# A change to a kernel

A Trainium2 kernel in Tile. Each change is traced through the code before it is run; then its result is given, and at the end why.

## The inputs

From the reference program:

~~~python
D_MODEL = 1024
BATCH = 1
SEQ = 512
DEPTH = 1
D_CONV = D_MODEL // 2
CONV_WIDTH = 31
GROUP_DIM = 64
N_HEADS = 8
N_KV_HEADS = 2
HEAD_DIM = 64
D_ATTN = N_HEADS * HEAD_DIM
D_KV = N_KV_HEADS * HEAD_DIM
WINDOW = 128
BLOCK = 128
D_IN = 2 * D_CONV + D_ATTN + 2 * D_KV
N_GROUPS = 4
EXPERTS_PER_GROUP = 8
N_EXPERTS = N_GROUPS * EXPERTS_PER_GROUP
TOP_K = 2
D_EXPERT = D_MODEL // 4
ALPHA = (2.0 * DEPTH) ** 0.25
BETA = (8.0 * DEPTH) ** -0.25
EPS = 1e-5
NEG_INF = -1e30
kernel_name = "hymba_conformer_swa_sink_hmoe_deepnorm_adaln"
_drawn_inputs = setup_inputs
def setup_inputs(seed: int = 0) -> dict:
    key = jax.random.key(seed)
    ks = jax.random.split(key, 32)
    L, D = DEPTH, D_MODEL
    nrm = lambda k, shp, s: jax.random.normal(k, shp, jnp.float32) * s
    col_scale = jnp.concatenate([
        jnp.full((2 * D_CONV,), BETA), jnp.ones((D_ATTN + D_KV,)), jnp.full((D_KV,), BETA)])
    return {
        "x": nrm(ks[0], (BATCH, SEQ, D), 1.0),
        "c": nrm(ks[1], (BATCH, D), 1.0),
        "w_ada": nrm(ks[2], (L, D, 6 * D), 0.5 * D ** -0.5),
        "b_ada": nrm(ks[3], (L, 6 * D), 0.02),
        "w_in": nrm(ks[4], (L, D, D_IN), D ** -0.5) * col_scale,
        "b_in": nrm(ks[5], (L, D_IN), 0.02),
        "conv_w": nrm(ks[6], (L, CONV_WIDTH, D_CONV), CONV_WIDTH ** -0.5),
        "conv_b": nrm(ks[7], (L, D_CONV), 0.02),
        "conv_ln_g": 1.0 + nrm(ks[8], (L, D_CONV), 0.02),
        "conv_ln_b": nrm(ks[9], (L, D_CONV), 0.02),
        "conv_out_g": 1.0 + nrm(ks[10], (L, D_CONV), 0.02),
        "sinks": nrm(ks[11], (L, N_HEADS), 0.5),
        "attn_out_g": 1.0 + nrm(ks[12], (L, D_ATTN), 0.02),
        "w_out": nrm(ks[13], (L, D_CONV + D_ATTN, D), (D_CONV + D_ATTN) ** -0.5 * BETA),
        "b_out": nrm(ks[14], (L, D), 0.02),
        "ln1_g": 1.0 + nrm(ks[15], (L, D), 0.02),
        "ln1_b": nrm(ks[16], (L, D), 0.02),
        "w_router_group": nrm(ks[17], (L, D, N_GROUPS), D ** -0.5),
        "b_router_group": nrm(ks[18], (L, N_GROUPS), 0.01),
        "w_router_expert": nrm(ks[19], (L, D, N_EXPERTS), D ** -0.5),
        "b_router_expert": nrm(ks[20], (L, N_EXPERTS), 0.01),
        "w_gate": nrm(ks[21], (L, N_EXPERTS, D, D_EXPERT), D ** -0.5 * BETA),
        "w_up": nrm(ks[22], (L, N_EXPERTS, D, D_EXPERT), D ** -0.5 * BETA),
        "w_down": nrm(ks[23], (L, N_EXPERTS, D_EXPERT, D), D_EXPERT ** -0.5 * BETA),
        "ln2_g": 1.0 + nrm(ks[24], (L, D), 0.02),
        "ln2_b": nrm(ks[25], (L, D), 0.02),
    }
def setup_inputs(seed=0):
    import zlib
    import numpy as np
    out = dict(_drawn_inputs(seed))
    spreads = {}
    factors = {'b_ada': 4.806,
     'b_in': 5.545,
     'conv_b': 7.882,
     'conv_ln_g': 8.0,
     'conv_ln_b': 8.0,
     'conv_out_g': 8.0,
     'sinks': 8.0,
     'attn_out_g': 8.0,
     'b_out': 8.0,
     'ln1_g': 2.848,
     'ln1_b': 2.85,
     'w_router_group': 4.556,
     'b_router_group': 8.0,
     'w_router_expert': 4.519,
     'b_router_expert': 8.0,
     'w_gate': 4.15,
     'w_up': 3.991,
     'w_down': 4.012,
     'ln2_g': 2.859,
     'ln2_b': 2.806}
    for name, (base, spread) in spreads.items():
        noise = np.random.default_rng([zlib.crc32(name.encode()), seed]).standard_normal(out[name].shape)
        drawn = base * np.exp(spread * noise) if base else spread * noise
        out[name] = __import__('jax').numpy.asarray(drawn.astype(out[name].dtype))
    for name, factor in factors.items():
        out[name] = (out[name] * factor).astype(out[name].dtype)
    return out
~~~

## The kernel

This version passes the check below. Parts that the changes do not touch are left out, as marked.

~~~python
from contextlib import ExitStack
import concourse.bass as bass
import concourse.tile as tile
from concourse import mybir
from concourse.masks import make_identity
from concourse._compat import with_exitstack
F32 = mybir.dt.float32
F32R = mybir.dt.float32r
BF = mybir.dt.bfloat16
I32 = mybir.dt.int32
U32 = mybir.dt.uint32
AF = mybir.ActivationFunctionType
ALU = mybir.AluOpType
ET = mybir.EngineType
AX = mybir.AxisListType
P = 128
SEQ = 512
D = 1024
NB = 4
KD = 8
NE = 32
FE = 256
DC = 512
TAPS = 31
ALPHA = 2.0 ** 0.25
EPS = 1e-5
BIGN = -1e30
NOSLOT = 4096.0
@with_exitstack
def hymba_block(ctx, tc, x, c, w_ada, b_ada, w_in, b_in, conv_w, conv_b, conv_ln_g, conv_ln_b,
# ... lines 31 to 35 left out
    w_gate, w_up, w_down = w_gate[0], w_up[0], w_down[0]
    dbg = dbg or {}
    def pool(name, bufs=1, **kw):
        return ctx.enter_context(tc.tile_pool(name=name, bufs=bufs, **kw))
    cst = pool("cst")
    ringW = pool("ringW", NRW)
# ... lines 42 to 44 left out
    ps = ps1.enter_context(tc.tile_pool(name="ps", bufs=1, space=bass.MemoryType.PSUM))
    mid = ExitStack()
    pm_ = mid.enter_context(tc.tile_pool(name="mid", bufs=1))
    p1 = ExitStack()
    ph = p1.enter_context(tc.tile_pool(name="ph", bufs=1, side="right"))
    pc1 = p1.enter_context(tc.tile_pool(name="cst1", bufs=1, side="right"))
    inp = ExitStack()
    pi = inp.enter_context(tc.tile_pool(name="inp", bufs=1, side="right"))
    def psA(name):
        return ps.tile([P, 512], F32, tag="A", name=name, bufs=4)
    def psB(name):
        return ps.tile([P, 512], F32, tag="B", name=name, bufs=2)
    def pstp(name):
        return ps.tile([P, 512], F32, tag="tp", name=name, bufs=2)
    def w4(name, dt=F32):
        return pr.tile([P, D], dt, tag="w4", name=name, bufs=4)
    def k2(name, dt=F32):
        return ph.tile([P, 512], dt, tag="k2", name=name, bufs=3)
    def bcast(ap, n):
        return bass.AP(tensor=ap.tensor, offset=ap.offset, ap=[[0, n]] + [list(a) for a in ap.ap])
    V, S, T, G = nc.vector, nc.scalar, nc.tensor, nc.gpsimd
    class Ring:
        def __init__(self, pl, n):
            self.pl, self.n, self.todo, self.out, self.end = pl, n, [], 0, 0
        def push(self, key, load):
            self.todo.append((key, load))
            self.pump()
        def pump(self):
            while self.todo and self.out < self.end + self.n:
                key, load = self.todo.pop(0)
                ck[key] = self.pl.tile([P, 2048], F32, tag="ck", name="ck_" + "_".join(map(str, key)))
                load(ck[key])
                self.out += 1
        def done(self, n=1):
            self.end += n
            self.pump()
    ck = {}
    RW, RS = Ring(ringW, NRW), Ring(ringS, NRS)
# ... lines 83 to 85 left out
    xacc = cst.tile([P, NB, D], F32, name="xacc")
# ... lines 87 to 94 left out
    def later_load(dst, src):
        small_loads.append((dst, src))
    def some(n):
        for _ in range(min(n, len(small_loads))):
            nc.sync.dma_start(*small_loads.pop(0))
    def stage_rows(key, src, n):
        r = nrow[0]
        rows[key] = r
        nrow[0] += n
        later_load(stg[r:r + n, :], src)
# ... lines 105 to 117 left out
    bm = pc1.tile([P, 2, 512], F32, tag="bm", name="bm")
# ... lines 119 to 121 left out
    sinkb = pc1.tile([P, 8], F32, name="sinkb")
    later_load(sinkb, bcast(sinks[0], P))
    brb = pc1.tile([P, 40], F32, name="brb")
# ... lines 125 to 127 left out
    wr = pc1.tile([P, KD, 40], F32, name="wr")
# ... lines 129 to 131 left out
    l1g = cst.tile([P, KD], F32, name="l1g")
    later_load(l1g, ln1_g[0].rearrange("(p k) -> p k", k=KD))
    l1b = cst.tile([P, KD], F32, name="l1b")
    later_load(l1b, ln1_b[0].rearrange("(p k) -> p k", k=KD))
    def load_ada0(a, i):
        def go(t):
            src = w_ada[2 * i * P:2 * (i + 1) * P, 0:2048].rearrange("(kk p) (v h n) -> p kk v h n", kk=2, v=2, h=2)
            tv = t.rearrange("p (kk v n) -> p kk v n", kk=2, v=2)
            for kk in range(2):
                nc.sync.dma_start(tv[:, kk], src[:, kk, :, a, :])
        return go
    def load_in(c0, c1=None):
        def go(t):
            tv = t.rearrange("p (k c) -> p k c", k=KD)
            if c1 is None:
                nc.sync.dma_start(tv, w_in[:, c0:c0 + 256].rearrange("(k p) c -> p k c", p=P))
            else:
                for s, c_ in enumerate((c0, c1)):
                    nc.sync.dma_start(tv[:, :, s * P:(s + 1) * P], w_in[:, c_:c_ + P].rearrange("(k p) c -> p k c", p=P))
        return go
    def load_ada(s, k):
        return lambda t: nc.sync.dma_start(t, w_ada[k * P:(k + 1) * P, s * 2048:(s + 1) * 2048])
    for i in range(4):
        RS.push(("a0", 0, i), load_ada0(0, i))
# ... lines 156 to 171 left out
    ident = cst.tile([P, P], F32, name="ident")
    make_identity(nc, ident)
    identb = pc1.tile([P, P], BF, name="identb")
    G.tensor_copy(identb, ident)
    sel = pc1.tile([P, 2], F32, name="sel")
    V.tensor_add(sel, ident[:, 0:64:32], ident[:, 64:128:32])
    bd = pc1.tile([P, P], F32, name="bd")
# ... lines 179 to 181 left out
    on512 = pc1.tile([P, P], F32, name="on512")
    V.memset(on512, 1.0 / DC)
    onesb = cst.tile([P, P], BF, name="onesb")
    V.memset(onesb, 1.0)
    triu = cst.tile([P, P], BF, name="triu")
    G.affine_select(out=triu, in_=onesb, pattern=[[1, P]], compare_op=ALU.is_gt, fill=0.0,
                    base=0, channel_multiplier=-1)
    maskf = k2("maskf")[:, 0:256]
    V.memset(maskf, 0.0)
    G.affine_select(out=maskf[:, 0:128], in_=maskf[:, 0:128], pattern=[[1, P]],
                    compare_op=ALU.is_gt, fill=BIGN, base=0, channel_multiplier=-1)
    G.affine_select(out=maskf[:, 128:256], in_=maskf[:, 128:256], pattern=[[-1, P]],
                    compare_op=ALU.is_ge, fill=BIGN, base=0, channel_multiplier=1)
    maskb = pc1.tile([P, 256], BF, name="maskb")
    G.tensor_copy(maskb, maskf)
    iota1 = cst.tile([P, 512], F32, name="iota1")
    G.iota(iota1, pattern=[[1, 512]], base=0, channel_multiplier=0, allow_small_or_imprecise_dtypes=True)
    iota0 = cst.tile([P, 32], F32, name="iota0")
    G.iota(iota0, pattern=[[1, 32]], base=0, channel_multiplier=0, allow_small_or_imprecise_dtypes=True)
    epst = cst.tile([P, 1], F32, name="epst")
    V.memset(epst, EPS)
    mhalf = cst.tile([P, 1], F32, name="mhalf")
    V.memset(mhalf, -0.5)
    s4 = cst.tile([P, NB, 2, 4], F32, name="s4")
    V.memset(s4, 1.0)
    for k in range(2):
        G.iota(s4[:, :, k, 0], pattern=[[P, NB]], base=1, channel_multiplier=1, allow_small_or_imprecise_dtypes=True)
    tp = pstp("tp_stc")
    T.transpose(tp[:, 0:24], stc, ident[0:24, 0:24])
    colc = pc1.tile([P, 24], F32, name="colc")
    V.tensor_copy(colc, tp[:, 0:24])
    sil = pc1.tile([P, KD], F32, name="sil")
    S.activation(sil, colc[:, 0:KD], AF.Silu)
    crep = pc1.tile([P, KD, 32], F32, name="crep")
    V.tensor_copy(crep, sil[:, :, None].to_broadcast([P, KD, 32]))
    bsc1 = pc1.tile([P, KD], F32, name="bsc1")
    V.tensor_scalar(bsc1, colc[:, 16:24], 1.0, None, op0=ALU.add)
    col = pc1.tile([P, 64], F32, name="col")
    cw = pc1.tile([P, NB, 32], F32, name="cw")
    def C(key, i=0, n=1):
        r = rows[key] + i
        return col[:, r:r + n]
    def columns():
        tp = pstp("tp_stg")
        T.transpose(tp[:, 0:64], stg, ident[0:64, 0:64])
        V.tensor_copy(col, tp[:, 0:64])
        tp = pstp("tp_cw")
        for g in range(4):
            T.transpose(tp[:, g * 32:g * 32 + TAPS], cws[:, g * P:(g + 1) * P], ident[:TAPS, :TAPS])
        V.tensor_copy(cw[:, :, 0:TAPS], tp[:, :P].rearrange("p (g t) -> p g t", t=32)[:, :, 0:TAPS])
    xT = ph.tile([P, KD, SEQ], F32, tag="b16", name="xT", bufs=1)
    def x_t(k):
        tp = pstp("tp_x")
        for b in range(NB):
            T.transpose(tp[:, b * P:(b + 1) * P], xacc[:, b, k * P:(k + 1) * P], ident)
        (V.tensor_copy if k % 2 else S.copy)(xT[:, k, :], tp)
    def ada0(acc, a, i):
        t = ck["a0", a, i].rearrange("p (kk v n) -> p kk v n", kk=2, v=2)
        for kk in range(2):
            for v in range(2):
                j = 2 * kk + v
                T.matmul(acc[j * 32:(j + 1) * 32, :], crep[:, 2 * i + kk, :], t[:, kk, v, :], start=i == 0,
                         stop=i == 3, tile_position=(0, j * 32))
        RS.done()
    sh1 = pc1.tile([P, KD], F32, name="sh1")
    sc1 = pc1.tile([P, KD], F32, name="sc1")
    def finish0(acc, a):
        ms = k2("ms0")
        V.tensor_copy(ms, acc)
        pc = pstp("pc0")[:, 0:8]
        for q in range(4):
            T.matmul(pc[:, 2 * q:2 * q + 2], ms[:, q * P:(q + 1) * P], sel, start=True, stop=True)
        pv = pc.rearrange("p (q v) -> p v q", v=2)
        ks = slice(4 * a, 4 * a + 4)
        V.tensor_add(sc1[:, ks], pv[:, 1, :], bsc1[:, ks])
        V.tensor_add(sh1[:, ks], pv[:, 0, :], colc[:, 8 + 4 * a:12 + 4 * a])
    hh = pi.tile([P, KD, SEQ], F32R, name="hh")
    hl = pi.tile([P, KD, SEQ], F32R, name="hl")
    def h_hi(k):
        S.activation(hh[:, k, :], xT[:, k, :], AF.Identity, bias=sh1[:, k:k + 1], scale=sc1[:, k:k + 1])
    def h_lo(k):
        V.tensor_scalar(xT[:, k, :], xT[:, k, :], sc1[:, k:k + 1], sh1[:, k:k + 1], op0=ALU.mult, op1=ALU.add)
        V.tensor_sub(hl[:, k, :], xT[:, k, :], hh[:, k, :].bitcast(F32))
    vp = pm_.tile([P, 4, 30 + SEQ], F32, name="vp")
    V.memset(vp[:, :, 0:30], 0.0)
    kT = pm_.tile([P, SEQ], F32, name="kT")
    vt = pm_.tile([P, NB, P], F32, name="vt")
    units = []
    def src_u(g, half):
        return lambda: [ck["u", g].rearrange("p (k c) -> p k c", k=KD)[:, :, half * P:(half + 1) * P]]
    def src_q(j):
        return lambda: [ck["q", s].rearrange("p (k c) -> p k c", k=KD)[:, :, j * 64:(j + 1) * 64] for s in range(2)]
    def src_kv(half):
        return lambda: [ck["kv",].rearrange("p (k c) -> p k c", k=KD)[:, :, half * P:(half + 1) * P]]
    def split(u, a):
        srcs = units[u][1]()
        hi, lo = [pi.tile([P, 512], F32R, tag="w2", name=n, bufs=8).rearrange("p (k c) -> p k c", k=4)
                  for n in ("whi", "wlo")]
        w = P // len(srcs)
        for i, src in enumerate(srcs):
            cs = slice(i * w, (i + 1) * w)
            S.activation(hi[:, :, cs], src[:, 4 * a:4 * a + 4, :], AF.Copy)
            V.tensor_sub(lo[:, :, cs], src[:, 4 * a:4 * a + 4, :], hi[:, :, cs].bitcast(F32))
        return hi, lo
    def mm(acc, w, a):
        hi, lo = w
        for i, (l, r) in enumerate(((hi, hh), (lo, hh), (hi, hl))):
            for k in range(4):
                T.matmul(acc, l[:, k, :], r[:, 4 * a + k, :], start=a == 0 and i == 0 and k == 0,
                         stop=a == 1 and i == 2 and k == 3)
    vtaps, ptaps = [], []
    def conv_groups(gs):
        yps = {}
        def v(g, j):
            if j == 0:
                V.tensor_scalar(y[:, g, :], vp[:, g, 0:SEQ], cw[:, g, 0:1], C("cb", g), op0=ALU.mult, op1=ALU.add)
            else:
                V.scalar_tensor_tensor(y[:, g, :], vp[:, g, j:j + SEQ], cw[:, g, j:j + 1], y[:, g, :],
                                       op0=ALU.mult, op1=ALU.add)
        def p(g, j):
            if j == 1:
                yps[g] = pm_.tile([P, SEQ], F32, tag="yp", name="yp", bufs=2)
                S.activation(yps[g], vp[:, g, j:j + SEQ], AF.Copy, scale=cw[:, g, j:j + 1])
                return
            t = pm_.tile([P, SEQ], F32, tag="yt", name="yt", bufs=2)
            S.activation(t, vp[:, g, j:j + SEQ], AF.Copy, scale=cw[:, g, j:j + 1])
            G.tensor_tensor(yps[g], yps[g], t, op=ALU.add)
        def m(g):
            G.tensor_tensor(y[:, g, :], y[:, g, :], yps[g], op=ALU.add)
        vs = [0] + list(range(NPT + 1, TAPS))
        vtaps.extend(lambda g=g, j=j: v(g, j) for j in vs for g in gs)
        ptaps.extend(lambda g=g, j=j: p(g, j) for j in range(1, NPT + 1) for g in gs)
        ptaps.extend(lambda g=g: m(g) for g in gs)
    def fill(nv, np_):
        for lst, n in ((vtaps, nv), (ptaps, np_)):
            for _ in range(min(n, len(lst))):
                lst.pop(0)()
    held = {}
    def post_ua(g, acc):
        held[g] = acc
    def post_ub(g, acc):
        sg = pm_.tile([P, 512], F32, tag="sg", name="sg", bufs=2)
        S.activation(sg, acc, AF.Sigmoid, bias=C("bu", 4 + g))
        V.scalar_tensor_tensor(vp[:, g, 30:], held[g], C("bu", g), sg, op0=ALU.add, op1=ALU.mult)
        if g % 2:
            conv_groups((g - 1, g))
        RW.done()
    def post_q(j, acc):
        S.activation(qT[:, j, :], acc, AF.Identity, bias=C("bq", j))
        if j == 3:
            RW.done(2)
    def post_k(acc):
        S.activation(kT, acc, AF.Identity, bias=C("bkv", 0))
    def post_v(acc):
        vT = pm_.tile([P, 512], F32, tag="sg", name="vT", bufs=2)
        S.activation(vT, acc, AF.Identity, bias=C("bkv", 1))
        tp = pstp("tp_v")
        for b in range(NB):
            T.transpose(tp[:, b * P:(b + 1) * P], vT[:, b * P:(b + 1) * P], ident)
        V.tensor_copy(vt.rearrange("p b c -> p (b c)"), tp)
        RW.done()
    for g in range(4):
        units.append((f"u{g}a", src_u(g, 0), lambda a, g=g: post_ua(g, a)))
        units.append((f"u{g}b", src_u(g, 1), lambda a, g=g: post_ub(g, a)))
    for j in range(4):
        units.append((f"q{j}", src_q(j), lambda a, j=j: post_q(j, a)))
    units.append(("k", src_kv(0), post_k))
    units.append(("v", src_kv(1), post_v))
    modd = dram.tile([2, 4, 512], F32, name="modd")
# ... lines 351 to 367 left out
    def step(n):
        for _ in range(n):
            next(lat, None)
# ... lines 371 to 400 left out
    y = ph.tile([P, KD, SEQ], F32, tag="b16", name="y", bufs=1)
# ... lines 402 to 421 left out
    pr0 = rws.enter_context(tc.tile_pool(name="rows0", bufs=1, side="right", reuse_waits="tile"))
    row = {nm_: pr0.tile([P, D], F32, name="r" + nm_) for nm_ in ("lg", "g1")}
    nc.sync.dma_start(row["lg"], bcast(ln1_g[0], P))
    att = ExitStack()
    pa_ = att.enter_context(tc.tile_pool(name="att", bufs=1, side="right", reuse_waits="tile"))
    def load_wo(o):
        def go(t):
            tv = t.rearrange("p (k c) -> p k c", k=2)
            if o < 2:
                nc.sync.dma_start(tv, w_out[o * 256:(o + 1) * 256, :].rearrange("(k p) c -> p k c", p=P))
            else:
                wv = w_out[512:1024, :].rearrange("(s j c) n -> s c j n", s=2, j=4)
                for s in range(2):
                    nc.sync.dma_start(tv[s * 64:(s + 1) * 64], wv[s][:, 2 * (o - 2):2 * (o - 1), :])
        return go
# ... lines 437 to 439 left out
    def exp_table():
        i = S.preload_act_table_set("natural_log_exp_and_others")
        tc.keep_in_program_order(i)
    def rstd(pm, nm, rt=None):
        if rt is None:
            rt = pa_.tile([P, 512], F32, tag="t2", name=nm, bufs=4)
        S.activation(rt, pm, AF.Ln, bias=epst)
        S.activation(rt, rt, AF.Exp, scale=-0.5)
        return rt
    sinkj = pc1.tile([P, 8], F32, name="sinkj")
    V.tensor_copy(sinkj.rearrange("p (h s j) -> p h s j", h=2, s=2), sinkb.rearrange("p (s h j) -> p h s j", s=2, h=2))
    st_ = {}
    def scores(b):
        k0 = 0 if b else 1
        keys = slice((b - 1 + k0) * P, (b + 1) * P)
        mb = maskb[:, None, k0 * P:].to_broadcast([P, 2, 256 - k0 * P])
# ... lines 456 to 467 left out
    def soft(b):
        k0 = 0 if b else 1
        sp = st_[b]
        ex = pa_.tile([P, 4, 2, 256], F32, tag="ex", name="ex", bufs=2)
        nm = pa_.tile([P, 8], F32, tag="nm", name="nm", bufs=2)
        es = pa_.tile([P, 8], F32, tag="es", name="es", bufs=2)
        rs = pa_.tile([P, 8], F32, tag="rs", name="rs", bufs=2)
        for h in range(2):
# ... lines 476 to 481 left out
            for i in (2 * h, 2 * h + 1):
                for j in range(2):
                    q = 2 * i + j
                    S.activation(ex[:, i, j, k0 * P:], sp[i][:, j, k0 * P:], AF.Exp, bias=nm[:, q:q + 1],
                                 scale=0.125, accum_out=rs[:, q:q + 1])
            S.activation(es[:, hs], es[:, hs], AF.Exp)
        for h in range(2):
# ... lines 489 to 496 left out
    def values(b):
        k0 = 0 if b else 1
        ex = st_[b]
        pts = {}
        for kt in range(k0, 2):
            for s in range(2):
# ... lines 503 to 505 left out
                pT = pa_.tile([P, 512], F32, tag="pT", name="pT", bufs=4)
                (V.tensor_copy if s else S.copy)(pT, tp)
                pts[kt, s] = pT
        po = psB("po")
# ... lines 510 to 513 left out
        sq = pa_.tile([P, 512], F32, tag="t2", name="sqa", bufs=4) if b < NB - 1 else k2("sqa")
        S.activation(sq, po, AF.Square)
        st_[b] = po, sq
    def att_rms(b, rt=None):
        po, sq = st_[b]
        pm = pstp("pm")
        T.matmul(pm, bd, sq, start=True, stop=True)
        rt = rstd(pm, "rta", rt)
        for j in range(4):
            js = slice(j * P, (j + 1) * P)
            V.scalar_tensor_tensor(yA[:, j, b * P:(b + 1) * P], po[:, js], C("ag", j), rt[:, js],
                                   op0=ALU.mult, op1=ALU.mult)
    def conv_mean():
        pm = pstp("lnm")
        for g in range(4):
            T.matmul(pm, on512, y[:, g, :], start=g == 0, stop=g == 3)
        for g in range(4):
            V.tensor_sub(y[:, g, :], y[:, g, :], pm)
            S.activation(vp[:, g, 0:512], y[:, g, :], AF.Square)
    def conv_norm():
        pv = pstp("lnv")
        for g in range(4):
            T.matmul(pv, on512, vp[:, g, 0:512], start=g == 0, stop=g == 3)
        rc = rstd(pv, "rc")
        for g in range(4):
            V.tensor_mul(y[:, g, :], y[:, g, :], rc)
    def conv_silu():
        for g in range(4):
            tc.keep_in_program_order(S.activation(y[:, g, :], y[:, g, :], AF.Silu, bias=C("cbb", g), scale=C("cg", g)))
        exp_table()
        for g in range(4):
            S.activation(vp[:, g, 0:512], y[:, g, :], AF.Square)
    def conv_rms():
        pms = []
        for g in range(4):
            pms.append(psA("rm"))
            T.matmul(pms[g], bd, vp[:, g, 0:512], start=True, stop=True)
        for g in range(4):
            rt = rstd(pms[g], "rtr")
            V.scalar_tensor_tensor(y[:, g, :], y[:, g, :], C("cog", g), rt, op0=ALU.mult, op1=ALU.mult)
    exp_table()
    scores(0)
    step(1)
    soft(0)
    step(1)
    scores(1)
    fill(6, 4)
    step(1)
    values(0)
    step(1)
    soft(1)
    fill(99, 99)
    step(1)
    scores(2)
    step(1)
    values(1)
    step(1)
    att_rms(0)
    step(1)
    conv_mean()
    step(1)
    soft(2)
    step(1)
    conv_norm()
    scores(3)
    values(2)
    att_rms(1)
    conv_silu()
    soft(3)
    conv_rms()
    values(3)
    att_rms(2)
    step(99)
    row["bo"] = pc1.tile([P, D], F32, tag="bm", name="rbo")
    nc.sync.dma_start(row["bo"], bcast(b_out[0], P))
    nc.sync.dma_start(row["g1"], bcast(flat[0, 0:1024], P))
    sh2 = cst.tile([P, KD], F32, name="sh2")
    sc2 = cst.tile([P, KD], F32, name="sc2")
    nc.sync.dma_start(sh2, flat[0, 1024:2048].rearrange("(p k) -> p k", k=KD))
    nc.sync.dma_start(sc2, flat[1, 0:1024].rearrange("(p k) -> p k", k=KD))
    wo = [ck["wo", i // 2][:, (i % 2) * D:(i % 2 + 1) * D] for i in range(KD)]
    if "yc" in dbg:
        nc.sync.dma_start(dbg["yc"], y)
    mid.close()
    att.close()
    ringB = pool("ringB", NRB, reuse_waits="tile")
    pr = rws.enter_context(tc.tile_pool(name="rows", bufs=1, side="right", reuse_waits="tile"))
    ctx.enter_context(tc.manual_schedule())
    V.tensor_mul(row["bo"], row["bo"], row["g1"])
    S.activation(row["lg"], row["lg"], AF.Copy, scale=ALPHA)
    seq = [ringW] * NRW + [ringS] * (NRS - 4) + [ringB] * NRB + [ringS] * 4
    NR = len(seq)
    nck = [0]
    W = {}
    def echunk(name, dt=F32):
        t = seq[nck[0] % NR].tile([P, 2048], dt, tag="ck", name=name)
        nck[0] += 1
        return t
    def load_gu(e, a):
        t = echunk(f"gu{e}_{a}").rearrange("p (m k f) -> p m k f", m=2, k=4)
        for m, w in enumerate((w_gate, w_up)):
            nc.sync.dma_start(t[:, m], w[e].rearrange("(p k) f -> p k f", k=KD)[:, 4 * a:4 * a + 4, :])
        W[e, a] = t
    def load_dn(e):
        t = echunk(f"dn{e}").rearrange("p (k n) -> p k n", k=2)
        nc.sync.dma_start(t, w_down[e].rearrange("(k p) n -> p k n", p=P))
        W[e, 2] = t
    loads = []
    for q in range(8):
        es = [8 * j + q for j in range(4)]
        for e in es:
            loads += [lambda e=e, a=a: load_gu(e, a) for a in range(2)] + [lambda e=e: load_dn(e)]
    def emit_loads(upto):
        while loads and nck[0] < upto:
            loads.pop(0)()
    emit_loads(NR - 4)
    xhd = dram.tile([SEQ, D], F32, name="xhd")
    Gc = cst.tile([P, KD], F32, name="Gc")
    Bc = cst.tile([P, KD], F32, name="Bc")
    Aall = cst.tile([P, NB, 32], BF, name="Aall")
    def router_columns():
        V.tensor_scalar(sc2, sc2, 1.0, None, op0=ALU.add)
        V.tensor_mul(Gc, l1g, sc2)
        V.tensor_mul(Bc, l1b, sc2)
        V.tensor_add(Bc, Bc, sh2)
        Bb = w4("Bb").rearrange("p (k t) -> p k t", k=KD)
        V.tensor_copy(Bb, Bc[:, :, None].to_broadcast([P, KD, P]))
        return Bb
    def router_weights(Bb):
        pl = pstp("tp_rb")
        for k in range(KD):
            T.matmul(pl[:, 0:40], Bb[:, k, :], wr[:, k, :], start=k == 0, stop=k == KD - 1)
        V.tensor_add(brb, brb, pl[:, 0:40])
        V.tensor_mul(wr, wr, Gc[:, :, None].to_broadcast([P, KD, 40]))
    def small(nm, n, dt=F32):
        return pr.tile([P, n], dt, tag=f"s_{nm}{n}", name=nm, bufs=2 if nm in ("mv", "ve", "rst", "nmr", "st") else 1)
    sx = {}
    def oproj(b, hf, mids={}):
        t = xacc[:, b, :]
        if hf == 0:
            sx[b, "st"] = small("st", 12)
        st = sx[b, "st"]
        fs = slice(hf * 512, (hf + 1) * 512)
        V.scalar_tensor_tensor(t[:, fs], t[:, fs], ALPHA, row["bo"][:, fs], op0=ALU.mult, op1=ALU.add)
        po = psA("po")
        for i, k in enumerate([4, 5, 6, 7, 0, 1, 2, 3]):
# ... lines 660 to 662 left out
        tm = k2("tm")
        V.tensor_mul(tm, po, row["g1"][:, fs])
        V.tensor_add(t[:, fs], t[:, fs], tm)
        V.bn_stats(st[:, hf * 6:(hf + 1) * 6], t[:, fs])
    def norm1(b):
# ... lines 668 to 673 left out
        G.tensor_tensor(rst, ve, mhalf, op=ALU.pow)
# ... lines 675 to 678 left out
        tv = t.rearrange("t (p k) -> t p k", k=KD)
        h = P if b < NB - 1 else P // 2
        S.activation(xhv[:, 0:h], tv[:, 0:h], AF.Identity, bias=nmr, scale=rst)
        if h < P:
            V.tensor_scalar(xhv[:, h:], tv[:, h:], rst, nmr, op0=ALU.mult, op1=ALU.add)
        nc.sync.dma_start(xhd[b * P:(b + 1) * P, :], xh)
        sx[b, "xh"] = xh
    def residual1(b):
        tv = xacc[:, b, :].rearrange("t (p k) -> t p k", k=KD)
        G.tensor_tensor(tv, sx[b, "xh"].rearrange("t (k p) -> t p k", p=P),
                        row["lg"].rearrange("t (p k) -> t p k", k=KD), op=ALU.mult)
    def transposed(b):
        xh = sx[b, "xh"]
        xhT = w4("xhT").rearrange("p (k t) -> p k t", k=KD)
        for hf in range(2):
            tp = pstp("tp_h")
            for q in range(4):
                T.transpose(tp[:, q * P:(q + 1) * P], xh[:, (4 * hf + q) * P:(4 * hf + q + 1) * P], ident)
            (V.tensor_copy if hf and b == NB - 1 else S.copy)(
                xhT[:, 4 * hf:4 * hf + 4, :].rearrange("p k t -> p (k t)"), tp)
        sx[b, "xhT"] = xhT
    def logits(b):
        for k in range(KD):
            T.matmul(pls[:, b, :], sx[b, "xhT"][:, k, :], wr[:, k, :], start=k == 0, stop=k == KD - 1)
    rt_ = {}
    def choose(bs):
        pl = pls[:, bs[0]:bs[-1] + 1, :]
        n = len(bs)
        b0 = bs[0]
        lg = small("lg", 40 * n).rearrange("p (b c) -> p b c", b=n)
        V.tensor_add(lg, pl, brb[:, None, :].to_broadcast([P, n, 40]))
        g8 = small("g8", 8 * n).rearrange("p (b c) -> p b c", b=n)
        gi = small("gi", 8 * n, U32).rearrange("p (b c) -> p b c", b=n)
        for i in range(n):
            V.max(out=g8[:, i, :], in_=lg[:, i, 0:8])
        for i in range(n):
            V.max_index(gi[:, i, :], g8[:, i, :], lg[:, i, 0:8])
        gf = small("gf", n)
        V.tensor_copy(gf, gi[:, :, 0])
# ... lines 718 to 721 left out
        for i in range(n):
            V.scalar_tensor_tensor(em[:, i, :].rearrange("p (g e) -> p g e", g=4),
                                   om[:, i, :, None].to_broadcast([P, 4, 8]), BIGN,
                                   lg[:, i, 8:40].rearrange("p (g e) -> p g e", g=4), op0=ALU.mult, op1=ALU.add)
        e8 = small("e8", 8 * n).rearrange("p (b c) -> p b c", b=n)
        ei = small("ei", 8 * n, U32).rearrange("p (b c) -> p b c", b=n)
# ... lines 728 to 733 left out
        E = Eall[:, 2 * b0:2 * (b0 + n), :]
# ... lines 735 to 738 left out
        dd = small("dd", 6 * n).rearrange("p (b c) -> p b c", b=n)
        V.tensor_sub(dd[:, :, 0:4], lg[:, :, 0:4], g8[:, :, 0:1].to_broadcast([P, n, 4]))
        V.tensor_sub(dd[:, :, 4:6], e8[:, :, 0:2], e8[:, :, 0:1].to_broadcast([P, n, 2]))
        S.activation(dd, dd, AF.Exp)
        rt_[b0] = dd
    def rank(bs):
        for b in bs:
            T.matmul(prk[:, b, :], triu, Aall[:, b, :], start=True, stop=b == 0, skip_group_check=True)
            for bb in range(b):
                T.matmul(prk[:, b, :], onesb, Aall[:, bb, :], start=False, stop=bb == b - 1, skip_group_check=True)
    def first_slots(bs):
        n = len(bs)
        b0 = bs[0]
        E = Eall[:, 2 * b0:2 * (b0 + n), :]
# ... lines 753 to 757 left out
        R = R32[:, 2 * b0:2 * (b0 + n), :]
# ... lines 759 to 763 left out
    def slots0(bs):
        for b in bs:
            for k in range(2):
                c = 2 * b + k
                for j in range(4):
                    T.matmul(psl[j * 32:(j + 1) * 32, 0:8], R32[:, c, :], Ltok[:, c, 8 * j:8 * j + 8],
                             start=c == 0, stop=c == 7, tile_position=(0, j * 32), skip_group_check=True)
# ... lines 771 to 784 left out
    def tables(b):
        L = pr.tile([P, 2, 4, 32], F32R, tag="L", name="L", bufs=2)
# ... lines 787 to 791 left out
        def products():
            for k in range(2):
                c = 2 * b + k
                for j in range(4):
                    T.matmul(psl[j * 32:(j + 1) * 32, 8:24], R32[:, c, :], L[:, k, 1:3, 8 * j:8 * j + 8].bitcast(F32),
                             start=False, stop=c == 7, tile_position=(0, j * 32), skip_group_check=True)
                T.matmul(ptab, L[:, k].rearrange("p a e -> p (a e)"), Rs[k], start=c == 0, stop=c == 7,
                         skip_group_check=True)
        return products
    Eall = pr.tile([P, 2 * NB, 32], F32, name="Eall")
    R32 = pr.tile([P, 2 * NB, 32], F32, name="R32")
    Ltok = pr.tile([P, 2 * NB, 32], F32, name="Ltok")
    rkall = pr.tile([P, 2 * NB], F32, name="rkall")
# ... lines 805 to 812 left out
    psl = psA("psl")[:, 0:32]
    oproj(0, 1)
    router_weights(Bb)
    norm1(0)
    for b in range(1, NB):
        oproj(b, 0)
        transposed(b - 1)
        residual1(b - 1)
        if b < NB - 1:
            oproj(b, 1, {2: lambda: logits(b - 1)})
        else:
            done = []
            early = [0, 1, 2]
            oproj(b, 1, {1: lambda: (logits(2), choose(early)), 6: lambda: rank(early),
                         7: lambda: (first_slots(early), gates(early), done.append(tables(0)))})
            slots0(early)
            done[0]()
        norm1(b)
    emit_loads(NR - 3)
    done = tables(1)
    transposed(3)
    logits(3)
    done()
    choose([3])
    residual1(3)
    rank([3])
    first_slots([3])
    slots0([3])
    NS = 8 + 4 * 32
    tk = cst.tile([P, NS], F32, name="tk")
    gt = cst.tile([P, NS], F32, name="gt")
    tk2 = cst.tile([P, 32], F32, name="tk2")
    gt2 = cst.tile([P, 32], F32, name="gt2")
    ixa = cst.tile([P, NS], F32, name="ixa")
    idx = cst.tile([P, NS], I32, name="idx")
    def index(c0, c1):
        V.tensor_scalar(ixa[:, c0:c1], tk[:, c0:c1], 0.0, NOSLOT, op0=ALU.is_equal, op1=ALU.mult)
        V.scalar_tensor_tensor(idx[:, c0:c1], tk[:, c0:c1], -1.0, ixa[:, c0:c1], op0=ALU.add, op1=ALU.add)
    V.tensor_copy(tk[:, 0:8], psl[:, 0:8])
    index(0, 8)
    done = tables(2)
    done()
    gates([3])
    done = tables(3)
    done()
    rws.close()
    p1.close()
    mg = pool("mg", side="right", reuse_waits="tile")
    mo = pool("mo", side="right", reuse_waits="tile")
    xgb, xgx = [], []
    for i in range(NX + 2):
        t = (mg if i < 4 else mo).tile([P, D], F32, name=f"xg{i}")
        (xgx if i else xgb).append(t)
    G.memset(xgb[0], 0.0)
    def gather(slot, t, r=P):
        G.indirect_dma_start(out=t[0:r], out_offset=None, in_=xhd,
                             in_offset=bass.IndirectOffsetOnAxis(ap=idx[0:r, slot:slot + 1], axis=0),
                             bounds_check=SEQ - 1, oob_is_err=False)
    gather(0, xgb[0])
    for t in xgx:
        G.memset(t, 0.0)
    for b in range(NB):
        T.matmul(pcn, onesb, Aall[:, b, :], start=b == 0, stop=b == NB - 1, skip_group_check=True)
    cnt = cst.tile([P, 32], I32, name="cnt")
    V.tensor_copy(cnt, pcn)
    tmp = mo.tile([P, 4, 512], F32, name="gs")
    tab = tmp[:, 0:2, :].rearrange("p a n -> p (a n)")[:, 0:544]
    V.memset(tab[:, 512:544], 0.0)
    V.tensor_copy(tab[:, 0:512], ptab)
    bsl = tmp[:, 2, 0:16]
    V.tensor_copy(bsl, psl[:, 8:24])
    V.tensor_add(gt[:, 0:8], bsl[:, 0:8], bsl[:, 8:16])
    tb2 = tmp[:, 1, 128:256]
    V.tensor_copy(tb2.rearrange("p (r c) -> p r c", r=2), tab[:, None, 32:96].to_broadcast([P, 2, 64]))
    ps2 = pstp("tp_s2")[:, 0:P]
    T.transpose(ps2, tb2, ident)
    x2 = tmp[:, 1, 256:352]
    V.tensor_copy(x2, ps2[:, 0:96])
    V.tensor_copy(tk2, x2[:, 0:32])
    V.tensor_add(gt2, x2[:, 32:64], x2[:, 64:96])
    psx = pstp("tp_sx")
    for j in range(4):
        T.transpose(psx[:, j * P:(j + 1) * P], tab[:, 32 + j * P:32 + (j + 1) * P], ident)
    V.tensor_copy(tmp[:, 3, :], psx)
    xsl = tmp[:, 3, :].rearrange("p (j a e) -> p j a e", j=4, a=4)
    V.tensor_copy(tk[:, 8:NS].rearrange("p (j e) -> p j e", j=4), xsl[:, :, 0, :])
    index(8, NS)
    V.tensor_add(gt[:, 8:NS].rearrange("p (j e) -> p j e", j=4), xsl[:, :, 1, :], xsl[:, :, 2, :])
    if "xhd" in dbg:
        nc.sync.dma_start(dbg["xhd"], xhd)
        nc.sync.dma_start(dbg["x1d"].rearrange("(b p) n -> p b n", p=P), xacc)
        nc.sync.dma_start(dbg["tk"], tk)
        nc.sync.dma_start(dbg["gt"], gt)
        nc.sync.dma_start(dbg["cnt"], cnt)
    ps1.close()
    pe = pool("pe", space=bass.MemoryType.PSUM, reuse_waits="tile")
    def psR(name):
        return pe.tile([P, 512], F32, tag="r", name=name, bufs=7)
    g2r = mo.tile([P, D], F32, name="g2r")
    nc.sync.dma_start(g2r, bcast(flat[1, 1024:2048], P))
    l1br = tmp[:, 2:4, :].rearrange("p a n -> p (a n)")
    nc.sync.dma_start(l1br, bcast(ln1_b[0], P))
    emit_loads(NR)
    sel2 = mo.tile([P, 64], F32, name="sel2")
    V.tensor_add(sel2, ident[:, 0:64], ident[:, 64:128])
    def to_xt(xg, nm="x", n=P):
        xt = mo.tile([P, KD, P], F32, name="xt" + nm)[:, :, 0:n]
        for hf in range(2):
            tp = psR("tp_g")
            for q in range(4):
                T.transpose(tp[:, q * n:(q + 1) * n], xg[0:n, (4 * hf + q) * P:(4 * hf + q + 1) * P], ident[0:n, 0:n])
            for q in range(4):
                k = 4 * hf + q
                if q < XTA:
                    S.activation(xt[:, k, :], tp[:, q * n:(q + 1) * n], AF.Identity, bias=Bc[:, k:k + 1],
                                 scale=Gc[:, k:k + 1])
                else:
                    V.tensor_scalar(xt[:, k, :], tp[:, q * n:(q + 1) * n], Gc[:, k:k + 1], Bc[:, k:k + 1],
                                    op0=ALU.mult, op1=ALU.add)
        return xt
    def one_hot(tcol):
        oh = mo.tile([P, SEQ], F32R, tag="oh", name="oh", bufs=NOH)
        V.tensor_scalar(oh, iota1, 1.0, tcol, op0=ALU.add, op1=ALU.is_equal)
        return oh
    def fold(e, eng=G):
        eng.tensor_tensor(W[e, 2], W[e, 2], g2r[:, None, :].to_broadcast([P, 2, D]), op=ALU.mult)
    def scaled(pys, gate, g2=False):
        ys = []
        for n in range(2):
            yh = mo.tile([P, 512], F32R, tag="yh", name="yh", bufs=2)
            yl = mo.tile([P, 512], F32R, tag="yl", name="yl", bufs=2)
            if g2:
# ... lines 945 to 947 left out
                V.tensor_sub(yl, t, yh.bitcast(F32))
            else:
                S.activation(yh, pys[n], AF.Copy, scale=gate)
                V.scalar_tensor_tensor(yl, pys[n], gate, yh.bitcast(F32), op0=ALU.mult, op1=ALU.subtract)
            ys.append((yh, yl))
        return ys
    def add(pc, b, n):
        fs = slice(n * 512, (n + 1) * 512)
        V.tensor_add(xacc[:, b, fs], xacc[:, b, fs], pc)
    def combine(oh, ys):
        for n in range(2):
            pcs = [psR("pc") for b in range(NB)]
            for i in range(2):
                for b, pc in enumerate(pcs):
                    T.matmul(pc, oh[:, b * P:(b + 1) * P], ys[n][i], start=i == 0, stop=i == 1)
            for b, pc in enumerate(pcs):
                add(pc, b, n)
    def extra(slot, e, xt):
        at = mo.tile([P, 2, P], F32, tag="at", name="at", bufs=1)
        oh = one_hot(tk[:, slot:slot + 1])
        def a_t(a, k):
            tp = psR("tp_a")
            T.transpose(tp[:, 0:P], a, ident)
            V.tensor_copy(at[:, k, :], tp[:, 0:P])
        gus = [psR("gu0"), psR("gu1")]
        for h in range(2):
            for k in range(KD):
                T.matmul(gus[h][:, 0:FE], xt[:, k, :], W[e, k // 4][:, :, k % 4, h * P:(h + 1) * P],
                         start=k == 0, stop=k == KD - 1)
                if h and k == 4:
                    a_t(a, 0)
            a = mo.tile([P, P], F32, tag="a", name="a", bufs=2)
# ... lines 980 to 982 left out
        for k in range(2):
            if k:
                a_t(a, 1)
            for n in range(2):
                T.matmul(pys[n], at[:, k, :], W[e, 2][:, k, n * 512:(n + 1) * 512], start=k == 0, stop=k == 1)
        combine(oh, scaled(pys, gt[:, slot:slot + 1], e % 8 in (0, 7)))
    def extra64(e, xt):
        at = mo.tile([P, 2, P], F32, tag="at", name="at", bufs=1)
        oh = one_hot(tk2[:, e:e + 1])
        def part(h):
            gp = psR("gp2")
            for k in range(4):
                for i in range(2):
                    T.matmul(gp[i * 64:(i + 1) * 64, 0:FE], xt[:, 2 * k + i, :],
                             W[e, k // 2][:, :, (2 * k + i) % 4, h * P:(h + 1) * P],
                             start=k == 0, stop=k == 3, tile_position=(0, i * 64))
            gs = mo.tile([P, FE], F32, tag="gs2", name="gs2", bufs=2)
            S.copy(gs, gp[:, 0:FE])
            return gs
        def act(h, gs):
            ag = psR("ag")
            for i in range(2):
                T.matmul(ag[:, i * 64:(i + 1) * 64], gs[:, i * P:(i + 1) * P], sel2, start=True, stop=True)
            a = mo.tile([P, P], F32, tag="a", name="a", bufs=2)[:, 0:64]
            S.activation(a, ag[:, 0:64], AF.Silu)
            V.tensor_mul(at[:, h, 0:64], a, ag[:, 64:128])
        gs0 = part(0)
        gs1 = part(1)
        act(0, gs0)
        act(1, gs1)
        pys = [psR("py0"), psR("py1")]
        for n in range(2):
            for k in range(2):
                T.matmul(pys[n][k * 64:(k + 1) * 64, :], at[:, k, 0:64], W[e, 2][:, k, n * 512:(n + 1) * 512],
                         start=True, stop=True, tile_position=(0, k * 64))
        combine(oh, scaled(pys, gt2[:, e:e + 1], e % 8 in (0, 7)))
    ENG = [ET.PE, ET.Activation, ET.DVE, ET.Pool]
    ns = {}
    def count(e, engines):
        return nc.values_load(cnt[0:1, e:e + 1], min_val=0, max_val=SEQ, engines=engines,
                              skip_runtime_bounds_check_because="counts of 512 tokens")
    def counts(q):
        if q < 8:
            ns[q] = [count(8 * j + q, ENG) for j in range(4)]
    def fetch(q, j):
        e = 8 * j + q
        n = count(e, [ET.Pool])
        with tc.If(n > 32):
            with tc.If(n > 96) as big:
                gather(8 + e, xgx[j])
            with big.Else():
                gather(8 + e, xgx[j], 64)
    def more(q, j, n):
        e = 8 * j + q
        bufs = [xgx[j], xgx[NX]]
        def block(b):
            if b < 3:
                with tc.If(n > 32 + P * (b + 1)):
                    gather(8 + 32 * (b + 1) + e, bufs[(b + 1) % 2])
            extra(8 + 32 * b + e, e, to_xt(bufs[b % 2]))
            if b < 3:
                with tc.If(n > 32 + P * (b + 1)):
                    block(b + 1)
        with tc.If(n > 32):
            with tc.If(n > 96) as big:
                block(0)
            with big.Else():
                extra64(e, to_xt(bufs[0], n=64))
    def base(q, xt):
        es = [8 * j + q for j in range(4)]
        last = q == 7
        gu = pe.tile([P, 512], F32, name="gub")
        def gate_up(ks, js):
            for k in ks:
                for j in js:
                    T.matmul(gu[j * 32:(j + 1) * 32, :], xt[:, k, j * 32:(j + 1) * 32], W[es[j], k // 4][:, :, k % 4, :],
                             start=k == 0, stop=k == KD - 1, tile_position=(0, j * 32))
        def down(py, n, js):
            for k in range(2):
                for j in js:
                    T.matmul(py[j * 32:(j + 1) * 32, :], at[:, k, j * 32:(j + 1) * 32],
                             W[es[j], 2][:, k, n * 512:(n + 1) * 512], start=k == 0, stop=k == 1,
                             tile_position=(0, j * 32))
        if last:
            gate_up(range(KD), range(3))
            more(q, 3, ns[q][3])
            for b in range(NB):
                V.scalar_tensor_tensor(xacc[:, b, :], l1br, ALPHA, xacc[:, b, :], op0=ALU.mult, op1=ALU.add)
            gate_up(range(KD), [3])
            oh = one_hot(tk[:, q:q + 1])
        else:
            oh = one_hot(tk[:, q:q + 1])
            gate_up(range(4), range(4))
            counts(q + 1)
            gate_up(range(4, KD), range(4))
        a = mo.tile([P, FE], F32, name="ab")
        S.activation(a, gu[:, 0:FE], AF.Silu)
        V.tensor_mul(a, a, gu[:, FE:2 * FE])
        if last:
            nxt = [[residual(b, n) for n in range(2)] for b in range(2)]
        else:
            nxt = to_xt(xgb[0], "b")
        at = mo.tile([P, 2, P], F32, name="atb")
        tp = psR("tp_a")
        for k in range(2):
            T.transpose(tp[:, k * P:(k + 1) * P], a[:, k * P:(k + 1) * P], ident)
        V.tensor_copy(at.rearrange("p k t -> p (k t)"), tp[:, 0:2 * P])
        pys = [psR("py") for n in range(2)]
        for js in [[0, 1, 2], [3]] if last else [[0, 1, 2, 3]]:
            for n in range(2):
                down(pys[n], n, js)
        return nxt, oh, scaled(pys, gt[:, q:q + 1], q in (0, 7))
    def residual(b, n):
        pc = psR("pc")
        T.matmul(pc, ident, xacc[:, b, n * 512:(n + 1) * 512], start=True, stop=False, skip_group_check=True)
        return pc
    counts(0)
    for j in range(4):
        fetch(0, j)
    xt = to_xt(xgb[0], "b")
    for q in range(8):
        if q < 7:
            gather(q + 1, xgb[0])
        if q == 0:
            xt, oh, ys = base(q, xt)
            combine(oh, ys)
        for j in range(4):
            if 0 < q < 7:
                fold(8 * j + q)
            if q < 7 or j < 3:
                more(q, j, ns[q][j])
            if q < 7:
                fetch(q + 1, j)
        if q:
            xt, oh, ys = base(q, xt)
            if q < 7:
                combine(oh, ys)
        emit_loads(12 * (q + 1) + NR)
    rows2 = echunk("rw").rearrange("p (a n) -> p a n", a=2)
    for i, src in enumerate((ln2_g[0], ln2_b[0])):
        nc.sync.dma_start(rows2[:, i, :], bcast(src, P))
    def f_small(nm, n):
        return mo.tile([P, n], F32, tag=nm, name=nm, bufs=2)
    def f_add(b):
        G.tensor_tensor(xacc[:, b, :], xacc[:, b, :], rows2[:, 1, :], op=ALU.add)
        nc.sync.dma_start(out[b * P:(b + 1) * P, :], xacc[:, b, :])
    pcs = xt
    for b in range(NB):
        if b >= len(pcs):
            pcs.append([residual(b, n) for n in range(2)])
        st = f_small("stf", 12)
        for n in range(2):
            pc = pcs[b][n]
            for i in range(2):
                T.matmul(pc, oh[:, b * P:(b + 1) * P], ys[n][i], start=False, stop=i == 1, skip_group_check=True)
            V.bn_stats(st[:, n * 6:(n + 1) * 6], pc)
        mv = f_small("mvf", 2)
        V.bn_aggr(mv, st)
        ve = f_small("vef", 1)
        V.tensor_scalar(ve, mv[:, 1:2], EPS, None, op0=ALU.add)
        rst = f_small("rstf", 1)
        G.tensor_tensor(rst, ve, mhalf, op=ALU.pow)
        if b:
            f_add(b - 1)
        t = xacc[:, b, :]
        for n in range(2):
            fs = slice(n * 512, (n + 1) * 512)
            V.scalar_tensor_tensor(t[:, fs], pcs[b][n], mv[:, 0:1], rows2[:, 0, fs], op0=ALU.subtract, op1=ALU.mult)
        if b < NB - 1:
            S.activation(t, t, AF.Copy, scale=rst)
        else:
            V.scalar_tensor_tensor(t[:, 0:512], t[:, 0:512], rst, rows2[:, 1, 0:512], op0=ALU.mult, op1=ALU.add)
            S.activation(t[:, 512:D], t[:, 512:D], AF.Copy, scale=rst)
            G.tensor_tensor(t[:, 512:D], t[:, 512:D], rows2[:, 1, 512:D], op=ALU.add)
            for n in range(2):
                fs = slice(n * 512, (n + 1) * 512)
                nc.sync.dma_start(out[b * P:(b + 1) * P, fs], t[:, fs])
TCK = dict(schedule_with_timeline_sim=True)
NPT = 12
NVF = 5
NPF = 3
NRW = 3
NRS = 5
NRB = 7
NX = 4
NOH = 2
XTA = 4
_INS = ['x', 'c', 'w_ada', 'b_ada', 'w_in', 'b_in', 'conv_w', 'conv_b', 'conv_ln_g', 'conv_ln_b',
        'conv_out_g', 'sinks', 'attn_out_g', 'w_out', 'b_out', 'ln1_g', 'ln1_b', 'w_router_group',
        'b_router_group', 'w_router_expert', 'b_router_expert', 'w_gate', 'w_up', 'w_down', 'ln2_g', 'ln2_b']
_OUTS = [((1, 512, 1024), 'float32')]
def kernel(**inputs):
# ... lines 1175 to 1179 left out
    for name in _INS:
        a = _np.ascontiguousarray(inputs[name])
        arrays[f"in_{name}_dram"] = a
        args.append(nc.dram_tensor(f"in_{name}_dram", a.shape, mybir.dt.from_np(a.dtype), kind="ExternalInput").ap())
    for i, (shape, dtype) in enumerate(_OUTS):
        dt = mybir.dt.from_np(_np.dtype(dtype))
        args.append(nc.dram_tensor(f"out_{i}_dram", shape, dt, kind="ExternalOutput").ap())
# ... lines 1187 to 1191 left out
~~~

## The check

Each version is built for the chip and then run in the instruction-level simulator with its race detector on. The run must end, and the outputs must be finite and agree with the reference within bounds. A version can fail by a data race, a semaphore race, a deadlock, NaN or inf, wrong values, a read of memory that it has not written, or a refusal by the build. The simulator fills memory that was never written with NaN and refuses most reads of bytes that still belong to an earlier tile. Tile gives a tile its slot at its first write; tiles of one tag take their slots in the order in which the code first writes them, while other ready work may be reordered; a deadlock over slots is found when the kernel is built.

## Change 1, to the kernel above

~~~diff
--- before.py
+++ after.py
@@ -599,8 +599,8 @@
     ringB = pool("ringB", NRB, reuse_waits="tile")
     pr = rws.enter_context(tc.tile_pool(name="rows", bufs=1, side="right", reuse_waits="tile"))
     ctx.enter_context(tc.manual_schedule())
-    V.tensor_mul(row["bo"], row["bo"], row["g1"])
-    S.activation(row["lg"], row["lg"], AF.Copy, scale=ALPHA)
+    tc.keep_in_program_order(V.tensor_mul(row["bo"], row["bo"], row["g1"]))
+    tc.keep_in_program_order(S.activation(row["lg"], row["lg"], AF.Copy, scale=ALPHA))
     seq = [ringW] * NRW + [ringS] * (NRS - 4) + [ringB] * NRB + [ringS] * 4
     NR = len(seq)
     nck = [0]
@@ -863,13 +863,14 @@
     for i in range(NX + 2):
         t = (mg if i < 4 else mo).tile([P, D], F32, name=f"xg{i}")
         (xgx if i else xgb).append(t)
-    G.memset(xgb[0], 0.0)
+    for t in xgb + xgx[:3]:
+        G.memset(t, 0.0)
     def gather(slot, t, r=P):
         G.indirect_dma_start(out=t[0:r], out_offset=None, in_=xhd,
                              in_offset=bass.IndirectOffsetOnAxis(ap=idx[0:r, slot:slot + 1], axis=0),
                              bounds_check=SEQ - 1, oob_is_err=False)
     gather(0, xgb[0])
-    for t in xgx:
+    for t in xgx[3:]:
         G.memset(t, 0.0)
     for b in range(NB):
         T.matmul(pcn, onesb, Aall[:, b, :], start=b == 0, stop=b == NB - 1, skip_group_check=True)
@@ -1048,7 +1049,7 @@
                 block(0)
             with big.Else():
                 extra64(e, to_xt(bufs[0], n=64))
-    def base(q, xt):
+    def base(q, xt, extras):
         es = [8 * j + q for j in range(4)]
         last = q == 7
         gu = pe.tile([P, 512], F32, name="gub")
@@ -1063,7 +1064,11 @@
                     T.matmul(py[j * 32:(j + 1) * 32, :], at[:, k, j * 32:(j + 1) * 32],
                              W[es[j], 2][:, k, n * 512:(n + 1) * 512], start=k == 0, stop=k == 1,
                              tile_position=(0, j * 32))
-        if last:
+        if q == 0:
+            oh = one_hot(tk[:, q:q + 1])
+            gate_up(range(KD), range(4))
+            counts(q + 1)
+        elif last:
             gate_up(range(KD), range(3))
             more(q, 3, ns[q][3])
             for b in range(NB):
@@ -1078,6 +1083,7 @@
         a = mo.tile([P, FE], F32, name="ab")
         S.activation(a, gu[:, 0:FE], AF.Silu)
         V.tensor_mul(a, a, gu[:, FE:2 * FE])
+        extras()
         if last:
             nxt = [[residual(b, n) for n in range(2)] for b in range(2)]
         else:
@@ -1100,12 +1106,7 @@
     for j in range(4):
         fetch(0, j)
     xt = to_xt(xgb[0], "b")
-    for q in range(8):
-        if q < 7:
-            gather(q + 1, xgb[0])
-        if q == 0:
-            xt, oh, ys = base(q, xt)
-            combine(oh, ys)
+    def extras(q):
         for j in range(4):
             if 0 < q < 7:
                 fold(8 * j + q)
@@ -1113,10 +1114,14 @@
                 more(q, j, ns[q][j])
             if q < 7:
                 fetch(q + 1, j)
+    for q in range(8):
+        if q < 7:
+            gather(q + 1, xgb[0])
         if q:
-            xt, oh, ys = base(q, xt)
-            if q < 7:
-                combine(oh, ys)
+            extras(q)
+        xt, oh, ys = base(q, xt, lambda: extras(0) if q == 0 else None)
+        if q < 7:
+            combine(oh, ys)
         emit_loads(12 * (q + 1) + NR)
     rows2 = echunk("rw").rearrange("p (a n) -> p a n", a=2)
     for i, src in enumerate((ln2_g[0], ln2_b[0])):
~~~

### Trace

1. The hunks, in order.
 - Hunk 1 wraps `V.tensor_mul(row["bo"], ...)` and `S.activation(row["lg"], ...)` in `tc.keep_in_program_order`. It touches tiles `rbo`, `rg1` and `rlg`, with no new operand.
 - Hunk 2 moves the zeroing of `xgx[0..2]` ahead of `gather(0, xgb[0])`. `xgx[3]` and `xgx[4]` stay after it.
 - Hunk 3 gives `base` a third parameter, `extras`.
 - Hunk 4 gives q = 0 its own branch: one-hot, all of gate_up, then `counts(1)`.
 - Hunk 5 calls `extras()` after the SiLU product.
 - Hunks 6 and 7 make the per-j loop a function. For q = 0 it now runs inside `base`; for q = 1..7 it runs before `base`.
 - Tags touched include `oh` (2 slots), `a`, `at`, `ab`, `atb`, `xtx`, `xtb`, `yh`, `yl`, PSUM `r` (7) and `gub` (1).

2. Hunk 1. Could the added ordering close a cycle? The helper already takes what `S.activation` returns, in `conv_silu`. Both instructions sit after the loads of `row["bo"]`, `row["g1"]` and `row["lg"]` in the code. An edge that follows program order points the same way as the data edges, so it cannot form a cycle with them, and both instructions work in place on tiles already written, so neither waits for a new slot. The printed lines show no other effect of the helper.

3. Hunk 2, coverage. `range(NX + 2)` gives i = 0..5, so `xgb` holds xg0 and `xgx` holds xg1..xg5, five tiles. `xgb + xgx[:3]` is xg0..xg3 and `xgx[3:]` is xg4 and xg5. Every tile is still zeroed once, before `fetch(0, j)` gathers into `xgx[0..3]`. This matters because gathers skip out-of-range slots and leave the zeros in place. Coverage is complete.

4. Hunk 2, order. xg0..xg3 are in `mg`, over space freed by `rws.close()` and `p1.close()`. Could a Pool memset wait on something that Pool itself must do later? All users of the closed pools come earlier in the code: `residual1(3)`, `gates([3])`, `tables(3)`. The memsets wait only for earlier work. `gather(0, ...)` needs `idx[:, 0:1]`, made by `index(0, 8)`, also earlier. It is only delayed. No cycle.

5. Python scoping. `lambda: extras(0) if q == 0 else None` parses as a lambda over the conditional and is called within the same trip, so q is current. Inside `base` the parameter hides the outer function, and `extras()` takes no argument. For q = 7 the outer `extras(7)` does j = 0..2, and `base` still issues `more(7, 3, ...)`, so expert 31 is neither dropped nor doubled. For q = 1..6 the order is fold, more, fetch, base, combine, as before.

6. Counts. `ns[0]` comes from `counts(0)`. In the new q = 0 branch `counts(1)` runs before `extras()`, and `more(0, j, ns[0][j])` follows. `ns[0]` and `ns[1]` were already live together in the old q = 0 trip, where `base` loaded `ns[1]` before the extras. Register demand does not grow.

7. What `base(0)` holds across the extras. `gub` is read by the activation and by `V.tensor_mul` before `extras()`, so its bank has no pending reader. No `r` tile of `base` is open yet: `tp_a` and `py` come afterwards. `extra` needs two `gu`, `tp_a`, two `py`, then four `pc` at a time, against all 7 slots. PSUM demand is no worse than before.

8. Held SBUF tiles. `ab` has its own name, while `extra` and `extra64` use `a` with 2 slots, so the SiLU product survives. `atb`, `yh` and `yl` of `base` are first written after the extras. `xtb` has had its last gate_up read; `extra` writes `xtx`. The next `xtb`, from `to_xt(xgb[0], "b")`, comes after the extras and reads what `gather(1, xgb[0])` delivered. That gather is issued before `base`, and its write waits for the earlier `to_xt` reads.

9. The remaining held tile is `oh`. `oh = one_hot(tk[:, 0:1])` takes one of NOH = 2 slots and is read only by `combine(oh, ys)` after the extras. Meanwhile every `more(0, j)` writes one-hots: four nested blocks plus one `extra64`, so 5 tiles per j and 20 in all. Does the third tile wait on the base's slot, which only a later combine frees?
 - Each extra tile has its last read in its own `combine`, inside the same `extra` or `extra64`. In `block`, the call to `extra` finishes before `block(b + 1)` begins.
 - So at most one extra one-hot is live beside the base's: two tiles for two slots.
 - With slots taken from those that are free, trip j = 0 uses slot 1, its combine frees it, and j = 1, 2, 3 reuse slot 1 while slot 0 stays with the base.
 - Only a strict rotation would ask for slot 0 on the third tile and hang. The printed lines do not show a rotation; allocation by free slot closes this, with that assumption as the residual risk.

10. Does V block PE or the reverse through slot 1? The next `one_hot` on V waits for PE's combine matmuls of the previous extra. Those need `ys` and `r` slots, freed by V's `add` calls, which come before that `one_hot` in V's order. The chain moves forward.

11. Weights. At q = 0 `down` reads `W[e, 2]` for e = 0, 8, 16, 24 after the extras. `fold` runs only for 0 < q < 7, so these chunks are unfolded in both readers, and `scaled(..., g2)` covers q = 0 in both. No chunk is replaced meanwhile: NR = 3 + 1 + 7 + 4 = 15 are loaded, 12 serve q = 0, and `emit_loads(27)` follows the combine. Values agree.

12. Gather hazards. `fetch(1, j)` now precedes the base combine and writes `xgx[j]` after `more(0, j)` has read it, with dependencies tracked. `more(0, j)` with b = 1 or 3 uses `bufs[1] = xgx[4]`, zeroed in hunk 2's second loop. The Trainium skill warns that issue order does not order DMAs; here Tile's completion waits on the same tiles order gather against reader.

13. Accumulation into `xacc`. The extras of q = 0 now add before the base combine of q = 0. Both are `V.tensor_add` in V order and the sums differ only by rounding. Lines left out of `scaled` and `extra` are unchanged.

14. Weighing. No certain fault was found. The riskiest access is the base one-hot held over twenty extra one-hots in two slots. It closes because each extra's tile dies in its own `combine(oh, scaled(...))`, leaving the second slot to recycle. If the allocator rotated strictly, a build-time deadlock would come first. The forecast is a pass.

Verdict before the run: it passes the check (chance of passing: 75 in 100).

### Result

The version deadlocked.

~~~text
DeadlockException: Deadlock detected!
Tile gu9_0_4600 (needed by I-4601, InstDMACopy from kernel.py::615) is waiting for a slot of tag 'ck' of pool 'ringW' (bufs=3); all of that tag's slots are held by dn0_1648, gu0_0_1642, gu0_1_1645.
Tile oh_2414 (needed by I-2388, BassTileConditionalBlock from kernel.py::1047) is waiting for a slot of tag 'oh' (without tag= or offset=, a tile's tag is its name) of pool 'mo' (bufs=2); only 1 of that tag's slots is held (by oh_2327), but this control-flow block can't start until as many are free as its body uses.
If the tiles on a line above must be live at the same time, raise bufs= for their tag or give some of them another tag.
  line 1192, in kernel: with tile.TileContext(nc, **TCK) as tc:
~~~

## Trying a fix

Line 1047 is the outer `with tc.If(n > 32):` of `more`. Its body writes `oh` tiles, oh_2414 among them, and the block starts only when as many slots are free as the body uses. One of the 2 is held by oh_2327, the base one-hot that hunk 4 writes before `extras()` and that `combine(oh, ys)` reads after it. So the first extra block waits for a combine placed behind it. The `ck` line follows from that: chunk 15, gu9_0, needs a `ringW` slot, and expert 0's chunks wait for the same extras. With `NOH` = 2, the repair must leave both slots free at the blocks. Writing the base one-hot after `extras()` does so; q = 1..7 already write it after their blocks.

~~~diff
--- before.py
+++ after.py
@@ -1066,5 +1066,4 @@
                              tile_position=(0, j * 32))
         if q == 0:
-            oh = one_hot(tk[:, q:q + 1])
             gate_up(range(KD), range(4))
             counts(q + 1)
@@ -1085,4 +1084,6 @@
         V.tensor_mul(a, a, gu[:, FE:2 * FE])
         extras()
+        if q == 0:
+            oh = one_hot(tk[:, q:q + 1])
         if last:
             nxt = [[residual(b, n) for n in range(2)] for b in range(2)]
~~~

No `oh` tile is then live when a q = 0 block starts, as in the kernel that passed. Nothing reads the base one-hot before its combine, and `tk` and `iota1` stay unchanged. `ab` and `xtb` have their own tags, and no `r` tile is held, so no other printed tag repeats the slip. Space and slot counts stay the same. What remains is a hidden second fault in the new placement of the extras inside `base`. Chance of passing: 88 in 100.

The patched version passed the check.

The message shows that one free `oh` slot was too few for a q = 0 block, the pass shows that two are enough, and no second fault showed; the patched version was not run on a chip. The patch cures the fault and keeps the extras inside `base`. It gives up only writing the base one-hot ahead of those extras. Trips 1 to 7 need no such mend. No run tested the other hunks, the memset split among them, alone.

## Why change 1 failed

The rule that decides is in the message: a control-flow block starts only when as many slots of a tag are free as its whole body uses for tiles first written in it. One slot of two was free and was not enough, so the body's need is both. The count does not go beyond the tag's slots: the body of `more` writes five `oh` tiles, and the versions that pass build it with two slots. In the kernel before the change, `combine(oh, ys)` for q = 0 came before the loop over `more`, and the other trips wrote their one-hot after their extras.

On a chip. The build stops while the instructions are being ordered, so no program exists and nothing reaches a chip.

The trace in hindsight. Step 9 found the right place and then closed it wrongly. It counted live tiles, "two tiles for two slots". The only alternative it weighed was strict rotation, which is not what failed.

It did not ask what a conditional block needs in order to start. The printed `with tc.If(n > 32):` wraps all of `block(0)` and `extra64`, and a Tile `If` is scheduled as a discrete unit. With several `oh` tiles written in that body, a slot held across it by the enclosing code was the thing to test against `bufs=NOH`.

Step 10's forward chain considered instructions only, not the block's admission, and step 14 repeated the argument of step 9. Step 7's `r` count does stand under this rule, since `base` held none of those tiles there.

To carry over. When a Tile control-flow block comes to stand between a tile's first write and its last read, compare the slots of that tag left free with what the whole block's body uses for tiles first written in it, not with what is live at one moment inside it.
